# A change to a kernel

A Trainium2 kernel in Tile for eight cores. Each change is traced through the code before it is run; then its result is given, and at the end why.

## The inputs

From the reference program:

~~~python
D_MODEL = 1024
BATCH = 1
SEQ = 512
DEPTH = 2
GRID_W = 64
CTX_LEN = 256
RET_HEADS = 4
RET_DIM = 64
RET_W = RET_HEADS * RET_DIM
RET_CHUNK = 128
MLA_HEADS = 8
MLA_NOPE = 64
MLA_ROPE = 32
MLA_V = 64
MLA_Q_RANK = 256
MLA_KV_RANK = 128
MLA_W = MLA_HEADS * MLA_V
POOL_GROUPS = 4
POOL_WINDOWS = (2, 4, 8, 16)
POOL_W = D_MODEL - RET_W - MLA_W
POOL_GDIM = POOL_W // POOL_GROUPS
MIX_W = RET_W + MLA_W + POOL_W
IN_SIZES = (RET_W, RET_W, RET_W, RET_W, MLA_Q_RANK, MLA_KV_RANK, MLA_ROPE, POOL_W)
IN_W = sum(IN_SIZES)
D_FF = 4 * D_MODEL
Q_BLOCK = 128
ROPE_BASE = 10000.0
EPS = 1e-6
kernel_name = "hybrid_retention_mla_pool_dit"
_drawn_inputs = setup_float32
def setup_float32(seed: int = 0) -> dict:
    key = jax.random.key(0)
    ks = jax.random.split(key, 20)
    f32 = jnp.float32
    def nrm(k, shape, fan_in):
        return jax.random.normal(k, shape, f32) * (fan_in ** -0.5)
    def gain(k, shape):
        return 1.0 + 0.02 * jax.random.normal(k, shape, f32)
    base = 1.0 - 2.0 ** (-5.0 - jnp.arange(RET_HEADS, dtype=f32))
    logit = jnp.log(base) - jnp.log1p(-base)
    ret_decay_logit = jnp.broadcast_to(logit, (DEPTH, 2, RET_HEADS)) + 0.1 * jax.random.normal(ks[12], (DEPTH, 2, RET_HEADS), f32)
    return {
        "x": jax.random.normal(ks[0], (BATCH, SEQ, D_MODEL), f32),
        "c": jax.random.normal(ks[1], (BATCH, D_MODEL), f32),
        "ctx": jax.random.normal(ks[2], (BATCH, CTX_LEN, D_MODEL), f32),
        "c_ctx": jax.random.normal(ks[3], (D_MODEL,), f32),
        "w_ada": nrm(ks[4], (DEPTH, D_MODEL, 6 * D_MODEL), D_MODEL),
        "b_ada": 0.01 * jax.random.normal(ks[5], (DEPTH, 6 * D_MODEL), f32),
        "norm_mix": gain(ks[6], (DEPTH, D_MODEL)),
        "w_in": nrm(ks[7], (DEPTH, D_MODEL, IN_W), D_MODEL),
        "q_norm": gain(ks[8], (DEPTH, MLA_Q_RANK)),
        "w_uq": nrm(ks[9], (DEPTH, MLA_Q_RANK, MLA_HEADS * (MLA_NOPE + MLA_ROPE)), MLA_Q_RANK),
        "kv_norm": gain(ks[10], (DEPTH, MLA_KV_RANK)),
        "w_ukv": nrm(ks[11], (DEPTH, MLA_KV_RANK, MLA_HEADS * (MLA_NOPE + MLA_V)), MLA_KV_RANK),
        "ret_decay_logit": ret_decay_logit,
        "w_pool": nrm(ks[13], (DEPTH, POOL_GROUPS, POOL_GDIM, POOL_GDIM), POOL_GDIM),
        "pool_scale": 1.0 + 0.1 * jax.random.normal(ks[14], (DEPTH, POOL_W), f32),
        "w_out": nrm(ks[15], (DEPTH, MIX_W, D_MODEL), MIX_W),
        "norm_mlp": gain(ks[16], (DEPTH, D_MODEL)),
        "w_ff1": nrm(ks[17], (DEPTH, D_MODEL, D_FF), D_MODEL),
        "w_ff2": nrm(ks[18], (DEPTH, D_FF, D_MODEL), D_FF),
        "norm_final": gain(ks[19], (D_MODEL,)),
    }
def setup_float32(seed=0):
    import zlib
    import numpy as np
    out = dict(_drawn_inputs(seed))
    spreads = {}
    factors = {'norm_mix': 4.255, 'q_norm': 8.0, 'kv_norm': 8.0, 'norm_mlp': 2.839, 'norm_final': 2.899}
    for name, (base, spread) in spreads.items():
        noise = np.random.default_rng([zlib.crc32(name.encode()), seed]).standard_normal(out[name].shape)
        drawn = base * np.exp(spread * noise) if base else spread * noise
        out[name] = __import__('jax').numpy.asarray(drawn.astype(out[name].dtype))
    for name, factor in factors.items():
        out[name] = (out[name] * factor).astype(out[name].dtype)
    return out
def setup_inputs():
    return {k: jnp.asarray(v).astype(jnp.bfloat16) for k, v in setup_float32(0).items()}
~~~

## The kernel

This version passes the check below. Parts that the changes do not touch are left out, as marked.

~~~python
from contextlib import ExitStack
import numpy as np
import concourse.bass as bass
from concourse import mybir
from concourse.masks import make_identity
BF = mybir.dt.bfloat16
F32 = mybir.dt.float32
H16 = mybir.dt.float16
A = mybir.AluOpType
AF = mybir.ActivationFunctionType
X = mybir.AxisListType.X
EPS = 1e-6
def input_shard_spec():
    ax = ("core_a", "core_b", "hbm")
    return {
        "x": (None, ax, None),
        "ctx": (None, ax, None),
        "c": (None, ax),
        "c_ctx": (ax,),
        "w_ada": (None, ax, None),
        "w_ff1": (None, None, ax),
        "w_ff2": (None, ax, None),
    }
def _f16(a):
    return np.ascontiguousarray(a).astype(np.float16)
def _angles(dim):
    n = dim // 4
    inv = 10000.0 ** (-np.arange(n, dtype=np.float64) / n)
    t = np.arange(512)
    row, col = t // 64, t % 64
    return np.concatenate([row[:, None] * inv, col[:, None] * inv], axis=-1)
# ... lines 32 to 64 left out
def kernel(tc, ins, outs):
# ... lines 66 to 82 left out
    V, S, T, G, SP = nc.vector, nc.scalar, nc.tensor, nc.gpsimd, nc.sync
    sync_dep = mybir.DependencyInfo(mybir.DependencyClass.Sync, mybir.DependencyReason.DATA)
    pid = nc.partition_id()
    hf = pid // 4
    hd = pid % 4
    def after(i, *deps):
        for d in deps:
            tc.add_manual_dep(i.ins, d.ins.name, sync_dep, reason="pace")
        return i
    WARM = {3: 3}
    nps = [0]
    hot = [0]
    def heat(n):
        hot[0] = n
    def fill(t):
        n, hot[0] = hot[0], 0
        for _ in range(WARM.get(nps[0], 0) + n):
            T.matmul(t[:, 0:512], lhsT=wz[:, 0:128], rhs=wz[:], start=True, stop=True)
        nps[0] += 1
        return t
    def pA():
        return fill(psa.tile([128, 1024], F32, name=f"pA{nps[0]}_", tag="A"))
    def pB():
        return fill(psb.tile([128, 512], F32, name=f"pB{nps[0]}_", tag="B"))
    def st(shape, dt, name, l=""):
        return sb.tile(shape, dt, name=f"{name}{l}", tag=name)
    es.enter_context(tc.manual_schedule())
    rows1 = sb.tile([128, 128], BF, name="rows1")
    rows2 = sb.tile([14, 128], BF, name="rows2")
    crow = sb.tile([2, 128], BF, name="crow")
    ada = sb.tile([128, 6144], BF, name="ada")
    xt = sb.tile([96, 1024], BF, name="xt")
    wAg = sb.tile([128, 8, 256], BF, name="wAg")
    wAc = sb.tile([128, 8, 416], BF, name="wAc")
    wB = sb.tile([128, 8, 256], BF, name="wB")
    wuq = sb.tile([128, 2, 128], BF, name="wuq")
    wukv = sb.tile([128, 128], BF, name="wukv")
    wout = sb.tile([128, 8, 1024], BF, name="wout")
    w1 = sb.tile([128, 8, 512], BF, name="w1")
    w2 = sb.tile([128, 4, 1024], BF, name="w2")
    tabqk = sb.tile([128, 1024], H16, name="tabqk")
    tabq = sb.tile([128, 512], H16, name="tabq")
    tabk = sb.tile([128, 64], H16, name="tabk")
    perm = sb.tile([128, 128], H16, name="perm")
    band = sb.tile([128, 1280], H16, name="band")
    hbase = sb.tile([128, 2], F32, name="hbase")
    dec = sb.tile([1, 16], BF, name="dec")
    pscale = sb.tile([128, 2], BF, name="pscale")
    wpool = sb.tile([64, 2, 64], BF, name="wpool")
    def win(l):
        return ins["w_in"][l].rearrange("(k p) n -> p k n", p=128)
    def load_wac(l, k0, k1):
        return SP.dma_start(out=wAc[:, k0:k1], in_=win(l)[:, k0:k1, 1024:1440])
    def load_wag(l):
        return SP.dma_start(out=wAg[:], in_=win(l)[:, :, 768:1024])
    def load_wb(l, c, src):
        return SP.dma_start(out=wB[:, :, c:c + 64], in_=win(l)[:, :, bass.ds(hd * 64 + src, 64)])
    def load_small(l):
        src = ins["w_uq"][l].rearrange("(k p) n -> p k n", p=128)
        a = SP.dma_start(out=wuq[:, :, 0:96], in_=src[:, :, bass.ds(pid * 96, 96)])
        b = SP.dma_start(out=wukv[:], in_=ins["w_ukv"][l, :, bass.ds(pid * 128, 128)])
        return a, b
    def load_wout(l, i):
        src = ins["w_out"][l]
        if i < 2:
            return SP.dma_start(out=wout[0:64, 4 * i:4 * i + 4, :], in_=src[256 + 256 * i:512 + 256 * i, :].rearrange("(r p) n -> p r n", p=64))
        off = hf * 768 if i == 2 else 768 - hf * 768
        return SP.dma_start(out=wout[64:128, 4 * i - 8:4 * i - 4, :], in_=src[bass.ds(off, 256), :].rearrange("(r p) n -> p r n", p=64))
    def load_w1(l, k0, k1):
        return SP.dma_start(out=w1[:, k0:k1, :], in_=ins["w_ff1"][l].rearrange("(k p) n -> p k n", p=128)[:, k0:k1, :])
    def load_w2(l, k0, k1):
        return SP.dma_start(out=w2[:, k0:k1, :], in_=ins["w_ff2"][l].rearrange("(k p) n -> p k n", p=128)[:, k0:k1, :])
    def load_ada(l, j0, j1):
        return SP.dma_start(out=ada[:, j0 * 1024:j1 * 1024], in_=ins["w_ada"][l, :, j0 * 1024:j1 * 1024])
# ... lines 157 to 162 left out
    SP.dma_start(out=xt[64:96, :], in_=ins["ctx"][0])
    SP.dma_start(out=hbase[:], in_=d_base[bass.ds(pid, 1)].rearrange("o p n -> (o p) n"))
    SP.dma_start(out=rows1[0:96, :], in_=ins["b_ada"][:, :].rearrange("l (r p) -> (l r) p", p=128))
    SP.dma_start(out=rows1[96:112, :], in_=ins["norm_mix"][:, :].rearrange("l (r p) -> (l r) p", p=128))
    SP.dma_start(out=rows1[112:128, :], in_=ins["norm_mlp"][:, :].rearrange("l (r p) -> (l r) p", p=128))
    ident = sb.tile([128, 128], BF, name="ident")
    make_identity(nc, ident[:])
    eps = sb.tile([128, 1], F32, name="eps")
    V.memset(eps[:], EPS)
    wz = sb.tile([128, 512], BF, name="wz")
    V.memset(wz[:], 0.0)
    ones = {}
    for n in (1024, 256, 128, 64):
        ones[n] = sb.tile([128, 128], BF, name=f"ones{n}")
        V.memset(ones[n][:], 1.0 / n)
    one_row = sb.tile([1, 128], BF, name="one_row")
    V.memset(one_row[:], 1.0)
    mxz = sb.tile([128, 6, 97], H16, name="mxz")
    vv = sb.tile([128, 6, 128], H16, name="vv")
    mxa = sb.tile([128, 2, 4], F32, name="mxa")
    hL = sb.tile([128, 8, 512], H16, name="hL")
    hC = sb.tile([128, 8, 256], H16, name="hC")
    cL = sb.tile([128, 3, 512], H16, name="cL")
    cC = sb.tile([128, 3, 256], H16, name="cC")
    kf = sb.tile([128, 768], H16, name="kf")
    mixr = [sb.tile([128, 8, t], H16, name=f"mixr{t}") for t in (96, 64)]
    rcb = sb.tile([128, 8, 32], H16, name="rcb")
    rbc = [(mixr[1][:], rcb[:]), (mixr[0][:, :, 0:64], None)]
    LATP = ((0, 3), (3, 6), (6, 8))
    CTXP = ((0, 4), (4, 8))
    ffrL = [sb.tile([128, 8, (b - a) * 64], H16, name=f"ffrL{a}") for a, b in LATP]
    ffrC = [sb.tile([128, 8, (b - a) * 32], H16, name=f"ffrC{a}") for a, b in CTXP]
    modg = [sb.tile([128, 8, n], F32, name=f"modg{i}") for i, n in enumerate((32, 64, 96))]
    ofin = [wout[:, j, :].rearrange("p (b c) -> p b c", b=8) for j in range(4)]
    rcol = sb.tile([128, 1], F32, name="rcol")
    shared = [rcb[:], rcol[:], hL[:], hC[:], cL[:], cC[:], kf[64:96], wout[:]] + [t[:] for t in mixr + ffrL + ffrC + modg]
    io = sb.tile([128, 1280], H16, name="io")
    G.iota(io[:, 0:1024].rearrange("p (a b) -> p a b", a=4), [[-128, 4], [1, 256]], base=0, channel_multiplier=-1, allow_small_or_imprecise_dtypes=True)
    G.iota(io[:, 1024:1280].rearrange("p (a b) -> p a b", a=2), [[-128, 2], [1, 128]], base=0, channel_multiplier=-1, allow_small_or_imprecise_dtypes=True)
    iof = sb.tile([128, 512], H16, name="iof")
    G.iota(iof[:].rearrange("p (a b) -> p a b", a=2), [[-128, 2], [1, 256]], base=256, channel_multiplier=-1, allow_small_or_imprecise_dtypes=True)
    iob = sb.tile([128, 512], H16, name="iob")
# ... lines 205 to 210 left out
    def send(dst, src, repeat=None, rearrange=None, sync=None, sizes=None):
        s = sems.pop(0)
        inc = cc.remote_dma_broadcast_einops(dst, src, remote_sem=s, repeat=repeat, rearrange=rearrange, sizes=sizes)
        trig = cc.last_trigger
        cc.wait_inc(s, inc, acquire=[dst if sync is None else sync])
        return trig
    def send_tok(dst, src):
        n = dst.shape[2]
        return send(dst.rearrange("p k (r t) -> p k r t", r=8), src, repeat="R p k t -> S p k R t", sync=dst)
    pt = psb.tile([128, 144], BF, name="ptr", tag="B")
    T.transpose(pt[:, 142:144], crow[:], ident[0:2, 0:2])
    cT = sb.tile([128, 144], F32, name="cT")
    V.tensor_copy(cT[:, 142:144], pt[:, 142:144])
    cT2 = sb.tile([128, 14], F32, name="cT2")
    nfin = cT2[:, 0:8]
    sc = sb.tile([128, 2], F32, name="sc")
# ... lines 227 to 229 left out
    scb = sb.tile([128, 2], H16, name="scb")
    V.tensor_tensor(scb[:], sc[:], cT[:, 142:144], A.mult)
    modf = [sb.tile([128, 6, 8, 2], F32, name=f"modf{l}") for l in range(2)]
    ms_inst = []
    def mods_mm(j0, j1, act=False, dst=None):
        p = pB()
        n = (j1 - j0) * 16
        for m in range(j0 * 8, j1 * 8):
            o = (m - j0 * 8) * 2
            T.matmul(p[:, o:o + 2], lhsT=ada[:, m * 128:(m + 1) * 128], rhs=scb[:], start=True, stop=True)
        ms = st([128, n], F32, f"ms{n}") if dst is None else dst
        o = 0 if dst is None else j0 * 16
        ms_inst.append((S.copy if act else V.tensor_copy)(ms[:, o:o + n], p[:, 0:n]))
        return ms
    def mods_ag(dst, ms):
        return send(dst[:], ms[:], repeat="R p f -> S p R f")
    def mods_send(j0, j1, dst, act=False):
        return mods_ag(dst, mods_mm(j0, j1, act))
    def mods_recv(l, j0, j1, dst):
        mods_sum(l, j0, j1, dst)
        mods_bias(l, j0, j1)
    def mods_sum(l, j0, j1, dst):
        mv = modf[l][:, j0:j1].rearrange("p j k g -> p (j k g)")
        V.tensor_reduce(mv, dst[:].rearrange("p r c -> p c r"), axis=X, op=A.add)
    def mods_bias(l, j0, j1):
        n = (j1 - j0) * 16
        m3 = modf[l][:, j0:j1].rearrange("p j k g -> p (j k) g")
        bb = cT[:, 48 * l + j0 * 8:48 * l + j1 * 8].unsqueeze(2).to_broadcast([128, n // 2, 2])
        V.tensor_tensor(m3, m3, bb, A.add)
    def make_gain(l, j, c0, name):
        g = sb.tile([128, 8, 2], F32, name=name)
        nb = cT[:, c0:c0 + 8].unsqueeze(2).to_broadcast([128, 8, 2])
        V.scalar_tensor_tensor(g[:], modf[l][:, j], 1.0, nb, A.add, A.mult)
        return g
    TT = (64, 32)
    C0 = (0, 64)
    x = [sb.tile([128, 8, n], F32, name=f"x{n}") for n in TT]
    xg = [sb.tile([128, 8, n], F32, name=f"xg{n}") for n in TT]
    sq = [sb.tile([128, 8, n], BF, name=f"sq{n}") for n in TT]
    h = [sb.tile([128, 8, n], H16, name=f"h{n}") for n in TT]
    def build_lg():
        pd = pB()
        T.matmul(pd[:, 0:16], lhsT=one_row[:], rhs=dec[:], start=True, stop=True)
        V.tensor_copy(dsel[:].unsqueeze(2), pd[:, 0:16].rearrange("p (a h) -> p a h", h=4)[:, :, bass.ds(hd, 1)])
        S.activation(dab[:], dsel[:], AF.Abs)
        S.activation(dab[:], dab[:], AF.Exp, scale=-1.0)
        S.activation(dab[:], dab[:], AF.Ln, bias=1.0)
    def build_lg2():
        V.tensor_scalar(nlg[:], lg[:], -1.0, None, A.mult)
        V.tensor_scalar(lgb[:], lg[:], hbase[:, 0:1], None, A.mult)
        lgb1 = lgb[:].rearrange("p (l d) -> p l d", d=2)[:, :, 1]
        V.tensor_scalar(lgb1, lgb1, -1.0, None, A.mult)
    dsel = sb.tile([128, 4], F32, name="dsel")
    dab = sb.tile([128, 4], F32, name="dab")
    lg = sb.tile([128, 4], F32, name="lg")
    nlg = sb.tile([128, 4], F32, name="nlg")
    lgb = sb.tile([128, 4], F32, name="lgb")
    dpos = sb.tile([128, 1280], H16, name="dpos")
    def build_pos(op, dst):
        for lo, hi, c in ((0, 1024, 0), (1024, 1280, 1)):
            V.tensor_scalar(dst[:, lo:hi], io[:, lo:hi], hbase[:, c:c + 1], 0.0, A.add, op)
    D = [sb.tile([128, 1792], H16, name="D")] * 2
    E1 = sb.tile([128, 1280], H16, name="E1")
    E2 = sb.tile([128, 1280], H16, name="E2")
    E3 = sb.tile([128, 1024], H16, name="E3")
    def decay_exp_a(l):
        n = 1280 if l == 0 else 1024
        S.activation(E1[:, 0:n], dpos[:, 0:n], AF.Exp, scale=lg[:, 2 * l:2 * l + 1])
        S.activation(E2[:, 0:n], io[:, 0:n], AF.Exp, scale=nlg[:, 2 * l + 1:2 * l + 2])
    def decay_exp_b(l, part=0):
        if part == 0:
            S.activation(E3[:, 0:512], iof[:], AF.Exp, scale=lg[:, 2 * l:2 * l + 1], bias=lgb[:, 2 * l:2 * l + 1])
        else:
            S.activation(E3[:, 512:1024], iob[:], AF.Exp, scale=lg[:, 2 * l + 1:2 * l + 2], bias=lgb[:, 2 * l + 1:2 * l + 2])
    def decay_mul(l):
        e = G
        e.tensor_tensor(D[l][:, 0:1024], E1[:, 0:1024], E2[:, 0:1024], A.mult)
        if l == 0:
            e.tensor_tensor(D[l][:, 1536:1792], E1[:, 1024:1280], E2[:, 1024:1280], A.mult)
    def decay_add(l):
        G.tensor_tensor(D[l][:, 1024:1536], E3[:, 0:512], E3[:, 512:1024], A.add)
    mods_send(0, 2, modg[0])
    after(load_wac(0, 0, 4), ms_inst[0])
    load_wac(0, 4, 8)
    SP.dma_start(out=rows2[0:8, :], in_=ins["norm_final"][:].rearrange("(r p) -> r p", p=128))
# ... lines 315 to 317 left out
    load_wb(0, 64, 256)
    SP.dma_start(out=tabk[64:128, :], in_=d_kpe[bass.ds(pid, 1)].rearrange("o p n -> (o p) n"))
    px = psa.tile([128, 8, 64], BF, name="px", tag="A")
    px2 = psa.tile([128, 8, 32], BF, name="px2", tag="A")
# ... lines 322 to 326 left out
    def rstd0(g):
        c = slice(C0[g], C0[g] + TT[g])
        for k in range(8):
            T.matmul(pn[:, c], lhsT=ones[1024][:], rhs=sq[g][:, k, :], start=k == 0, stop=k == 7)
        S.activation(r0[g][:], pn[:, c], AF.Ln, bias=eps[:])
        S.activation(r0[g][:], r0[g][:], AF.Exp, scale=-0.5)
    def norm0(g):
        V.tensor_tensor(xg[g][:], x[g][:], r0[g][:].unsqueeze(1).to_broadcast([128, 8, TT[g]]), A.mult)
# ... lines 335 to 343 left out
    V.scalar_tensor_tensor(lg[:], dsel[:], 0.0, dab[:], A.min, A.subtract)
    mods_sum(0, 0, 2, modg[0])
    norm0(0)
    mods_bias(0, 0, 2)
    rstd0(1)
    def norm_sq(g, k0, k1, gain, eng=None):
        S.activation(sq[g][:, k0:k1], x[g][:, k0:k1], AF.Square)
        (eng or V).tensor_tensor(xg[g][:, k0:k1], x[g][:, k0:k1], gain[:, k0:k1, g:g + 1].to_broadcast([128, k1 - k0, TT[g]]), A.mult)
    def norm_sum(pn, g, k0, k1, off=None):
        o = C0[g] if off is None else off
        for k in range(k0, k1):
            T.matmul(pn[:, o:o + TT[g]], lhsT=ones[1024][:], rhs=sq[g][:, k, :], start=k == 0, stop=k == 7)
    def norm_rstd(pn, g, off=None):
        o = C0[g] if off is None else off
        r = st([128, TT[g]], F32, f"rn{g}")
        S.activation(r[:], pn[:, o:o + TT[g]], AF.Ln, bias=eps[:])
        S.activation(r[:], r[:], AF.Exp, scale=-0.5)
        return r
    def norm_apply(r, g, k0, k1, shift, out=True):
        shp = [128, k1 - k0, TT[g]]
        V.tensor_tensor(xg[g][:, k0:k1], xg[g][:, k0:k1], r[:].unsqueeze(1).to_broadcast(shp), A.mult)
        V.tensor_tensor(h[g][:, k0:k1], xg[g][:, k0:k1], shift[:, k0:k1, g:g + 1].to_broadcast(shp), A.add)
        dst = (hL, hC)[g]
        return send_tok(dst[:, k0:k1], h[g][:, k0:k1]) if out else None
    silug = sb.tile([128, 4, 96], H16, name="silug")
    def prep_weights(l):
        wk2 = st([128, 8, 64], BF, "wk2", l)
        V.tensor_copy(wk2[:, :, 0:32], wAc[:, :, 384:416])
        V.tensor_copy(wk2[:, :, 32:48], wAc[:, :, 400:416])
        V.tensor_copy(wk2[:, :, 48:64], wAc[:, :, 384:400])
        return wk2
    def prep_uq():
        V.tensor_copy(wuq[:, :, 96:112], wuq[:, :, 80:96])
        V.tensor_copy(wuq[:, :, 112:128], wuq[:, :, 64:80])
    def prep_vm0():
        wvm = sb.tile([128, 8], F32, name="wvm_0")
        wvt = sb.tile([128, 64], F32, name="wva", tag="xt")
        for k in range(4, 8):
            S.activation(wvt[:], wB[:, k, 128:192], AF.Copy, scale=1.0 / 64.0, accum_out=wvm[:, k:k + 1])
        buf = sb.tile([128, 4, 64], F32, name="wvt", tag="fsC4")
# ... lines 384 to 390 left out
    def prep_vm(l):
        wvm = st([128, 8], F32, "wvm", l)
        V.tensor_reduce(wvm[:], wB[:, :, 128:192], axis=X, op=A.add)
        V.tensor_scalar(wvm[:], wvm[:], 1.0 / 64.0, None, A.mult)
        return wvm
    def prep_v(l, wvm, eng):
        wvu = st([128, 8, 64], H16, "wvu", l)
        eng.tensor_tensor(wvu[:], wB[:, :, 128:192], wvm[:].unsqueeze(2).to_broadcast([128, 8, 64]), A.subtract)
        return wvu
    kt_inst = []
    wd = psa.tile([128, 1024], F32, name="wd", tag="A")
    def dum(n):
        for _ in range(n):
            T.matmul(wd[:, 0:512], lhsT=wz[:, 0:128], rhs=wz[:], start=True, stop=True)
# ... lines 405 to 410 left out
        def pk_mm(k0, k1):
            for k in range(k0, k1):
                T.matmul(pk[0:64, 0:n], lhsT=wk2[:, k, :], rhs=h[g][:, k, :], start=k == 0, stop=k == 7)
# ... lines 414 to 430 left out
    def own_stage(l, g, wk2):
        return own_red(l, g, own_mm(l, g, wk2))
# ... lines 433 to 460 left out
    def gate_stage(l):
        gate_act(l, gate_mm(l))
    def gate_mm(l):
        pg = pB()
        for i in range(2):
            for g in range(2 - l):
                for k in range(8):
                    T.matmul(pg[:, i * 128 + C0[g]:i * 128 + C0[g] + TT[g]], lhsT=wAg[:, k, i * 128:i * 128 + 128], rhs=h[g][:, k, :], start=k == 0, stop=k == 7)
        return pg
    def gate_act(l, pg):
        Tq = 96 if l == 0 else 64
        pgv = pg[:, 0:256].rearrange("p (i t) -> p i t", t=128)[:, :, 0:Tq]
        sg_ = st([128, 2, 96], F32, "sg", l)
        sg = sg_[:, :, 0:Tq]
        S.activation(sg, pgv, AF.Exp, scale=-1.0)
        S.activation(sg, sg, AF.Ln, bias=1.0)
        S.activation(sg, sg, AF.Exp, scale=-1.0)
        sv = silug[64:128, :, 0:Tq].rearrange("p (i e) t -> p e i t", e=2)
        for e in range(2):
            V.tensor_tensor(sv[:, e], pgv[e * 64:e * 64 + 64], sg[e * 64:e * 64 + 64], A.mult)
# ... lines 481 to 483 left out
    def qk_mm(M, k0, k1):
        if k0 == 0:
            M.qk = pB()
        for k in range(k0, k1):
            T.matmul(M.qk[:], lhsT=wB[:, k, 0:128], rhs=hL[:, k, :], start=k == 0, stop=k == 7)
    def qk_evac(M):
        l = M.l
        M.qks = st([128, 512], H16, "qks", l)
        S.copy(M.qks[:], M.qk[:])
        M.qh = st([64, 384], H16, "qh", l)
        M.kh = st([64, 768], H16, "kh", l)
    def qk_lat(M):
        qk_mm(M, 0, 8)
        qk_evac(M)
    def rope_a(M, eng=V):
        M.rt1 = st([128, 512], H16, "rt1", M.l)
        eng.tensor_tensor(M.rt1[:], M.qks[:], tabqk[:, 0:512], A.mult)
    def qk_rope(M):
        qk_perm(M)
        qk_rot(M)
    def qk_perm(M):
        M.pp = pp = pB()
        T.matmul(pp[:], lhsT=perm[:], rhs=M.qks[:], start=True, stop=True)
    def qk_rot(M):
        rt2 = st([128, 512], H16, "rt2", M.l)
        V.tensor_tensor(rt2[:], M.pp[:], tabqk[:, 512:1024], A.mult)
        M.rt2 = rt2
    def rope_b(M):
        rt1, rt2 = M.rt1, M.rt2
        V.tensor_tensor(M.qh[:, 0:256], rt1[0:64, bass.ds(hf * 256, 256)], rt2[0:64, bass.ds(hf * 256, 256)], A.add)
        V.tensor_tensor(M.kh[:, 0:512], rt1[64:128, :], rt2[64:128, :], A.add)
    def qk_ctx(M):
        qk = pB()
        for k in range(8):
            T.matmul(qk[:, 0:256], lhsT=wB[:, k, 0:128], rhs=hC[:, k, :], start=k == 0, stop=k == 7)
        S.copy(M.kh[:, 512:768], qk[64:128, 0:256])
        if M.l == 0:
            S.mul(M.qh[:, 256:384], qk[0:64, bass.ds(hf * 128, 128)], 0.125)
    def v_proj(M, t0, t1):
        vu = pB()
        for e, t in ((e, t) for e in range(2) for t in range(t0, t1)):
            for k in range(8):
                lt = hL[:, k, t * 128:t * 128 + 128] if t < 4 else hC[:, k, t * 128 - 512:t * 128 - 384]
                c = (t - t0) * 128 + (64 if e == 0 else 0)
                T.matmul(vu[:, c:c + 64], lhsT=lt, rhs=wB[:, k, 192:256] if e == 0 else M.wvu[:, k, :], start=k == 0, stop=k == 7)
        S.copy(M.vus[:, t0:t1], vu[:, 0:(t1 - t0) * 128].rearrange("p (a b) -> p a b", b=128))
    def mla_lat(M, mid=None):
# ... lines 531 to 539 left out
        for t in range(4):
            T.matmul(pv[:, t * 64:t * 64 + 64], lhsT=cL[:, 2, t * 128:t * 128 + 128], rhs=wukv[:, 64:128], start=True, stop=True)
        M.qf = st([128, 768], H16, "qf", l)
        qt = st([128, 512], H16, "qt", l)
        S.mul(M.qf[:, 0:512], qa[:], qscale)
        V.tensor_tensor(qt[64:128, :], M.qf[64:128, 0:512], tabq[64:128, :], A.mult)
        V.tensor_tensor(M.qf[64:96, 0:512], qt[64:96, :], qt[96:128, :], A.add)
        S.copy(kf[0:64, 0:512], kn[0:64, :])
        S.copy(vv[:, 0:4, 0:64], pv[:, 0:256].rearrange("p (a b) -> p a b", b=64))
    def mla_ctx(M):
        kn = pB()
        T.matmul(kn[0:64, 0:256], lhsT=wukv[:, 0:64], rhs=cC[:, 2, :], start=True, stop=True)
        S.copy(kf[0:64, 512:768], kn[0:64, 0:256])
        if M.l == 0:
            qa = pB()
            for m in range(2):
                T.matmul(qa[:, 0:256], lhsT=wuq[:, m, :], rhs=cC[:, m, :], start=m == 0, stop=m == 1)
            S.mul(M.qf[0:96, 512:768], qa[0:96, 0:256], qscale)
        pv = pB()
        for t in range(2):
            T.matmul(pv[:, t * 64:t * 64 + 64], lhsT=cC[:, 2, t * 128:t * 128 + 128], rhs=wukv[:, 64:128], start=True, stop=True)
        S.copy(vv[:, 4:6, 0:64], pv[:, 0:128].rearrange("p (a b) -> p a b", b=64))
    def mixview(t, l, lo, hi):
        Tq = 96 if l == 0 else 64
        return t[lo:hi, 0:4 * Tq].rearrange("p (r t) -> p r t", t=Tq)
    def pool_stage(M):
        l = M.l
        n = 384 if l == 0 else 256
        pp = pB()
        pv = mixview(pp, l, 0, 64)
        for t in range(4):
            T.matmul(pv[:, :, 0:64], lhsT=M.vus[:, t, 64:128], rhs=band[:, t * 256:t * 256 + 256].rearrange("p (r t) -> p r t", t=64), start=t == 0, stop=t == 3)
        if l == 0:
            for t in range(2):
                T.matmul(pv[:, :, 64:96], lhsT=M.vus[:, 4 + t, 64:128], rhs=band[:, 1024 + t * 128:1152 + t * 128].rearrange("p (r t) -> p r t", t=32), start=t == 0, stop=t == 1)
        pls = st([64, 384], H16, "pls", l)
        V.tensor_copy(pls[:, 0:n], pp[0:64, 0:n])
        if l == 0:
            V.tensor_copy(pscf[64:128, :], pscale[64:128, :])
        M.pls = pls
    def pool_out(M):
        l = M.l
        n = 384 if l == 0 else 256
        py = pB()
        T.matmul(py[64:128, 0:n], lhsT=wpool[:, l, :], rhs=M.pls[:, 0:n], start=True, stop=True)
        V.tensor_scalar(M.mix[64:128, bass.ds(4 - hf * 4, 4), :], mixview(py, l, 64, 128), pscf[64:128, l:l + 1], None, A.mult)
    def scores(M, t):
        s = pA()
        lq = M.qf[0:96, t * 128:t * 128 + 128]
        if t < 4:
            T.matmul(s[:, 0:512], lhsT=lq, rhs=kf[0:96, 0:512], start=True, stop=True)
            T.matmul(s[:, 512:768], lhsT=lq, rhs=kf[0:96, 512:768], start=True, stop=True)
        else:
            T.matmul(s[:, 0:256], lhsT=lq, rhs=kf[0:96, 512:768], start=True, stop=True)
        n = 768 if t < 4 else 256
        V.tensor_reduce(mxz[:, t, 96:97], s[:, 0:n], axis=X, op=A.max)
    def scores_lat(M, i):
        s = pA()
        for u in range(2):
            t = 2 * i + u
            T.matmul(s[:, u * 512:u * 512 + 512], lhsT=M.qf[0:96, t * 128:t * 128 + 128], rhs=kf[0:96, 0:512], start=True, stop=True)
        V.tensor_reduce(mxa[:, 0, 2 * i:2 * i + 2], s[:].rearrange("p (u k) -> p u k", u=2), axis=X, op=A.max)
    def scores_ctx(M, i):
        s = pB()
        for u in range(2):
            t = 2 * i + u
            T.matmul(s[:, u * 256:u * 256 + 256], lhsT=M.qf[0:96, t * 128:t * 128 + 128], rhs=kf[0:96, 512:768], start=True, stop=True)
        V.tensor_reduce(mxa[:, 1, 2 * i:2 * i + 2], s[:].rearrange("p (u k) -> p u k", u=2), axis=X, op=A.max)
        V.tensor_tensor(mxz[:, 2 * i:2 * i + 2, 96], mxa[:, 0, 2 * i:2 * i + 2], mxa[:, 1, 2 * i:2 * i + 2], A.max)
    def max_row(M, i):
        p = pB()
        for u in range(2):
            T.matmul(p[0:97, u * 128:u * 128 + 128], lhsT=mxz[:, 2 * i + u, :], rhs=ident[:], start=True, stop=True)
        S.mul(M.qf[96:97, i * 256:i * 256 + 256], p[96:97, 0:256], -1.0)
    def probs(M, i, jp):
        p = pB()
        for u in range(2):
            j = 2 * jp + u
            T.matmul(p[:, u * 256:u * 256 + 256], lhsT=kf[0:97, j * 128:j * 128 + 128], rhs=M.qf[0:97, i * 256:i * 256 + 256], start=True, stop=True)
        pv = p[:].rearrange("p (u q) -> p u q", u=2)
        if i < 2:
            S.activation(M.PT[i][:, 2 * jp:2 * jp + 2, :], pv, AF.Exp)
        else:
            S.activation(M.PTc[:], pv, AF.Exp)
    def pv_mm(M, i, mid=None):
        po = M.pos[i] = (pA() if i < 2 else pB())[:, 0:256]
        if i < 2:
            for t in range(6):
                if t == 4 and mid:
                    mid()
                T.matmul(po, lhsT=vv[:, t, :], rhs=M.PT[i][:, t, :], start=t == 0, stop=t == 5)
        else:
            for t in range(2):
                T.matmul(po, lhsT=vv[:, 4 + t, :], rhs=M.PTc[:, t, :], start=t == 0, stop=t == 1)
    def pv_ln(M, i):
        S.activation(M.rl[i][64:128, :], M.pos[i][64:128], AF.Ln)
    def pv_out(M, i):
        pv_ln(M, i)
        return pv_fin(M, i)
    def pv_fin(M, i):
        po = M.pos[i]
        rl = M.rl[i][64:128, :]
        S.activation(rl, rl, AF.Exp, scale=-1.0)
        if i < 2:
            dst, n = M.mix[0:64, 4 * i:4 * i + 4, 0:64], 64
        else:
            dst, n = M.mix[0:64, :, 64:96], 32
        return V.tensor_tensor(dst, po[0:64].rearrange("p (r t) -> p r t", t=n), rl.rearrange("p (r t) -> p r t", t=n), A.mult)
    def ret_scores(M, i):
        s = pB()
        if i < 3:
            for u in range(2):
                t = 2 * i + u
                T.matmul(s[:, u * 256:u * 256 + 256], lhsT=M.kh[:, t * 128:t * 128 + 128], rhs=M.qh[:, 0:256], start=True, stop=True)
            V.tensor_tensor(M.SA[:, i * 512:i * 512 + 512], s[:], D[M.l][:, i * 512:i * 512 + 512], A.mult)
        else:
            for u in range(2):
                T.matmul(s[:, u * 128:u * 128 + 128], lhsT=M.kh[:, 512 + u * 128:640 + u * 128], rhs=M.qh[:, 256:384], start=True, stop=True)
            V.tensor_tensor(M.SA[:, 1536:1792], s[:, 0:256], D[M.l][:, 1536:1792], A.mult)
    def ret_pv(M):
        L0 = M.l == 0
        M.pr = pr = pB()
        pv = mixview(pr, M.l, 64, 128)
        for t in range(6):
            T.matmul(pv[:, :, 0:64], lhsT=M.vus[:, t, 0:64], rhs=M.SA[:, t * 256:t * 256 + 256].rearrange("p (r t) -> p r t", t=64), start=t == 0, stop=t == 5)
        if L0:
            for t in range(2):
                T.matmul(pv[:, :, 64:96], lhsT=M.vus[:, 4 + t, 0:64], rhs=M.SA[:, 1536 + t * 128:1664 + t * 128].rearrange("p (r t) -> p r t", t=32), start=t == 0, stop=t == 1)
    def ret_sq(M):
        n, pr = 384 if M.l == 0 else 256, M.pr
        M.sqr = st([128, 384], BF, "sqr", M.l)
        S.activation(M.sqr[64:128, 0:n], pr[64:128, 0:n], AF.Square)
    def ret_out(M):
        ret_mm(M)
        ret_fin(M)
    def ret_mm(M):
        n = 384 if M.l == 0 else 256
        M.pw = pw = pB()
        T.matmul(pw[64:128, 0:n], lhsT=ones[64][64:128, 0:64], rhs=M.sqr[64:128, 0:n], start=True, stop=True)
    def ret_ln(M):
        n, pw = 384 if M.l == 0 else 256, M.pw
        M.rr = rr = st([128, 384], F32, "rr", M.l)
        S.activation(rr[64:128, 0:n], pw[64:128, 0:n], AF.Ln, bias=eps[64:128])
    def ret_fin(M):
        ret_ln(M)
        ret_end(M)
    def ret_end(M):
        n, rr = 384 if M.l == 0 else 256, M.rr
        S.activation(rr[64:128, 0:n], rr[64:128, 0:n], AF.Exp, scale=-0.5)
        mix, pr = M.mix, M.pr
        V.tensor_tensor(mix[64:128, bass.ds(hf * 4, 4), :], mixview(pr, M.l, 64, 128), mixview(rr, M.l, 64, 128), A.mult)
    def new_mix(l):
        M = Mix()
        M.l = l
        M.pos = {}
        M.mix = st([128, 8, 96 if l == 0 else 64], H16, f"mix{l}")
        M.vus = st([128, 6, 128], H16, "vus", l)
        M.PT = [st([128, 6, 256], H16, f"PT{i}", l) for i in range(2)]
        M.PTc = st([128, 2, 256], H16, "PTc", l) if l == 0 else None
        M.SA = st([128, 1792], H16, "SA", l)
        M.rl = [st([128, 256], F32, f"rl{i}", l) for i in range(3 - l)]
        return M
    def attend0(M, mods_a, mods_red, mods_b):
        scores(M, 0)
        scores(M, 1)
        rope_a(M)
        qk_ctx(M)
        qk_perm(M)
        scores(M, 2)
        max_row(M, 0)
        qk_rot(M)
        rope_b(M)
        heat(1)
        scores(M, 3)
        for jp in range(3):
            probs(M, 0, jp)
        decay_exp_b(0, 1)
        decay_add(0)
        v_proj(M, 0, 2)
        max_row(M, 1)
        ret_scores(M, 0)
        scores(M, 4)
        scores(M, 5)
        for jp in range(3):
            probs(M, 1, jp)
        v_proj(M, 2, 4)
        ret_scores(M, 1)
        max_row(M, 2)
        mods_a()
        probs(M, 2, 2)
        ret_scores(M, 2)
        ret_scores(M, 3)
        v_proj(M, 4, 6)
        pv_mm(M, 2)
        ret_pv(M)
        pool_stage(M)
        pv_out(M, 2)
        ret_sq(M)
        def ret_pool():
            ret_mm(M)
            pool_out(M)
        pv_mm(M, 0, ret_pool)
        ret_ln(M)
        pv_ln(M, 0)
        pv_mm(M, 1)
        mods_red()
        ret_end(M)
        send(mixr[0][64:128], M.mix[64:128], rearrange="R p S f -> S p R f")
        pv_fin(M, 0)
        trig = pv_out(M, 1)
        pg = gate_mm(0)
        send(mixr[0][0:64], M.mix[0:64], rearrange="R p S f -> S p R f")
        gain2, shf = mods_b()
        gate_act(0, pg)
        heat(6)
        return trig, gain2, ffn_bias(0, shf)
    def attend1(M):
        scores_ctx(M, 0)
        scores_ctx(M, 1)
        qk_perm(M)
        v_proj(M, 2, 3)
        max_row(M, 0)
        v_proj(M, 3, 4)
        qk_ctx(M)
        probs(M, 0, 0)
        max_row(M, 1)
        qk_rot(M)
        rope_b(M)
        probs(M, 0, 1)
        ret_scores(M, 0)
        probs(M, 0, 2)
        probs(M, 1, 0)
        ret_scores(M, 1)
        ret_scores(M, 2)
        probs(M, 1, 1)
        v_proj(M, 4, 6)
        probs(M, 1, 2)
        ret_pv(M)
        pool_stage(M)
        ret_sq(M)
        def ret_pool():
            ret_mm(M)
            pool_out(M)
        pv_mm(M, 0, ret_pool)
        ret_ln(M)
        pv_ln(M, 0)
        pv_mm(M, 1)
        ret_end(M)
        send(mixr[1][64:128], M.mix[64:128], rearrange="R p S f -> S p R f")
        pv_fin(M, 0)
        pv_ln(M, 1)
        pv_fin(M, 1)
        return send(mixr[1][0:64], M.mix[0:64], rearrange="R p S f -> S p R f")
    def out_proj(l, gain2):
        L0 = l == 0
        Tq = 96 if L0 else 64
        gs = (0, 1) if L0 else (0,)
        mr = mixr[l]
        V.tensor_tensor(mr[64:128, bass.ds(hf * 4, 4), :], mr[64:128, bass.ds(hf * 4, 4), :], silug[64:128, :, 0:Tq], A.mult)
        heat(0)
        for mp in range(4):
            po = pB()
            ks = slice(2 * mp, 2 * mp + 2)
            for u in range(2):
                m = 2 * mp + u
                for r in range(8):
                    T.matmul(po[:, u * 128:u * 128 + Tq], lhsT=wout[:, r, m * 128:m * 128 + 128], rhs=mr[:, r, :], start=r == 0, stop=r == 7)
            for g in gs:
                for u in range(2):
                    m = 2 * mp + u
                    V.scalar_tensor_tensor(x[g][:, m], po[:, u * 128 + C0[g]:u * 128 + C0[g] + TT[g]], modf[l][:, 2, m, g:g + 1], x[g][:, m], A.mult, A.add)
                eng = V if mp == 3 and g == 0 else G
                eng.tensor_tensor(h[g][:, ks], x[g][:, ks], gain2[:, ks, g:g + 1].to_broadcast([128, 2, TT[g]]), A.mult)
                if g == 0:
                    send_tok(hL[:, ks], h[0][:, ks])
                S.activation(sq[g][:, ks], x[g][:, ks], AF.Square)
    def ffn_norm(l):
        trig = None
        for g in range(2 - l):
            pn = pB()
            norm_sum(pn, g, 0, 8, off=0)
            r = st([128, TT[g]], F32, f"rn{g}")
            S.activation(r[:], pn[:, 0:TT[g]], AF.Ln, bias=eps[:])
            rh = st([128, TT[g]], H16, f"rh{g}", l)
            S.activation(rh[:], r[:], AF.Exp, scale=-0.5)
            send(rbc[l][g], rh[:], repeat="R p f -> S p R f", sync=rbc[l][g])
            if l == 0 and g == 0:
                trig = send_tok(hC[:], h[1][:])
        return trig
    def bias_shift(l, eng=V):
        shf = st([128, 8, 2], H16, "shf", l)
        eng.tensor_copy(shf[:], modf[l][:, 3])
        return shf
    def ffn_bias(l, shf):
        p = pB()
        for m in range(4):
            for k in range(8):
                T.matmul(p[:, 2 * m:2 * m + 2], lhsT=w1[:, k, m * 128:m * 128 + 128], rhs=shf[:, k, :], start=k == 0, stop=k == 7)
        b = st([128, 8], F32, "b16", l)
        S.mul(b[:], p[:, 0:8], 1.0 / 16.0)
        return b
    def ffn_scale(l, m, g, p):
        t = st([128, 512], H16, ("rt1", "rt2")[m % 2], f"_f{l}{m}{g}")
        tv = t[:, 0:8 * TT[g]]
        V.tensor_tensor(tv.rearrange("p (r t) -> p r t", r=8), p.rearrange("p (r t) -> p r t", r=8), rbc[l][g], A.mult)
        return tv
    def relu2a(act, m, g, p, b):
        c = slice(0, 512) if g == 0 else slice(512, 768)
        t = ffn_scale(0, m, g, p)
        S.activation(act[:, m, c], t, AF.Relu, scale=1.0 / 16.0, bias=b[:, 2 * m + g:2 * m + g + 1])
    def relu2b(act, m, g):
        c = slice(0, 512) if g == 0 else slice(512, 768)
        V.tensor_tensor(act[:, m, c], act[:, m, c], act[:, m, c], A.mult)
    def w1_piece(act, m, g, b):
        w1_mm(act, m, g, b)
        relu2b(act, m, g)
    def w1_mm(act, m, g, b):
        p = pB()
        n, src = (512, hL) if g == 0 else (256, hC)
        for k in range(8):
            T.matmul(p[:, 0:n], lhsT=w1[:, k, m * 128:m * 128 + 128], rhs=src[:, k, :], start=k == 0, stop=k == 7)
        relu2a(act, m, g, p[:, 0:n], b)
    def w1_head(l):
        pa = pA()
        trig = None
        if l:
            ffn_norm(l)
        for k in range(8):
            for m in range(2):
                T.matmul(pa[:, m * 512:m * 512 + 512], lhsT=w1[:, k, m * 128:m * 128 + 128], rhs=hL[:, k, :], start=k == 0, stop=k == 7)
            if k == 1 and l == 0:
                trig = ffn_norm(l)
                mods_mm(0, 2, dst=ms_next)
        return pa, trig
    def w2_piece(rhs, n, m, dst, scale, alt):
        p = pB()
        for k in range(4):
            T.matmul(p[:, 0:n], lhsT=w2[:, k, m * 128:m * 128 + 128], rhs=rhs(k), start=k == 0, stop=k == 3)
        pv = p[:, 0:n].rearrange("p (r t) -> p r t", r=8)
        if alt:
            return V.tensor_scalar(dst, pv, scale, None, A.mult)
        return S.activation(dst, pv, AF.Copy, scale=scale)
    def ff_send(dst, src):
        return send(dst, src.rearrange("p r m t -> p r (m t)"), rearrange="R p S f -> S p R f")
    def preadd(fr):
        V.tensor_tensor(fr[:, 0:4], fr[:, 0:4], fr[:, 4:8], A.add)
    def ff_reduce(fr, g, a, b, n, tok, m=8):
        pz = pA()
        for r in range(m):
            T.matmul(pz[:, 0:(b - a) * n], lhsT=ident[:], rhs=fr[:, r, :], start=r == 0, stop=r == m - 1)
        xv = x[g][:, a:b, tok:tok + n]
        V.tensor_tensor(xv, pz[:, 0:(b - a) * n].rearrange("p (m t) -> p m t", t=n), xv, A.add)
    def scale2(l):
        g2s = st([128, 8, 2], F32, "g2s", l)
        V.tensor_scalar(g2s[:], modf[l][:, 5], 256.0, None, A.mult)
        return g2s
    def ffn0(g2s, pa, fb):
        act = st([128, 4, 768], H16, "act", 0)
        M = new_mix(1)
        decay_exp_a(1)
        for m in range(2):
            relu2a(act, m, 0, pa[:, m * 512:m * 512 + 512], fb)
        decay_mul(1)
        w1_mm(act, 2, 0, fb)
        relu2b(act, 0, 0)
        relu2b(act, 1, 0)
        w1_mm(act, 3, 0, fb)
        mods_mm(2, 6, dst=ms_next)
        mods_ag(modg[2], ms_next)
        after(load_wb(1, 128, 512), ms_inst[-1])
        load_wb(1, 192, 1440)
        load_wac(1, 0, 8)
# ... lines 912 to 914 left out
        relu2b(act, 2, 0)
        w1_mm(act, 0, 1, fb)
        relu2b(act, 3, 0)
        w1_mm(act, 1, 1, fb)
        relu2b(act, 0, 1)
        w1_mm(act, 2, 1, fb)
        relu2b(act, 1, 1)
        w1_mm(act, 3, 1, fb)
        relu2b(act, 2, 1)
        relu2b(act, 3, 1)
        fsL = [st([128, 8, b - a, 64], H16, f"fsL{a}") for a, b in LATP]
        fsC = [st([128, 8, b - a, 32], H16, f"fsC{a}") for a, b in CTXP]
        cin = lambda k: act[:, k, 512:768]
        def ctx_w2(m):
            q = m // 4
            w2_piece(cin, 256, m, fsC[q][:, :, m - 4 * q], g2s[:, m, 1:2], False)
            if m % 4 == 3:
                ff_send(ffrC[q][:], fsC[q][:])
        pi = 0
        for m in range(8):
            a, b = LATP[pi]
            ev = w2_piece(lambda k: act[:, k, 0:512], 512, m, fsL[pi][:, :, m - a], g2s[:, m, 0:1], m in (1, 3, 5))
            if m == b - 1:
                trig_l = ff_send(ffrL[pi][:], fsL[pi][:])
                pi += 1
            if m == 2:
                after(load_w1(1, 0, 4), ev)
            if m == 7:
                after(load_w1(1, 4, 8), ev)
                load_wag(1)
            if m == 0:
                decay_exp_b(1, 0)
            if m == 1:
                mods_recv(1, 0, 6, modg[2])
                gain = make_gain(1, 1, 104, "gain1_1")
                gain_2 = make_gain(1, 4, 120, "gain2_1")
# ... lines 951 to 994 left out
        qk_mm(M, 2, 4)
        mla_lat(M, lambda: qk_mm(M, 4, 6))
        trig = own_stage(1, 1, wk2)
        send_tok(hC[:], h[1][:])
        scores_lat(M, 0)
# ... lines 1000 to 1005 left out
        v_proj(M, 1, 2)
        return M, trig, gain_2
    def ffn1_prep():
        g2row = sb.tile([128, 1024], F32, name="g2row", tag="wAg")
        for hh in range(2):
            p = pB()
            for bb in range(4):
                T.matmul(p[:, bb * 128:bb * 128 + 128], lhsT=g2r[:, 4 * hh + bb:4 * hh + bb + 1].to_broadcast([128, 128]), rhs=identh[:], start=True, stop=True)
            S.copy(g2row[:, hh * 512:hh * 512 + 512], p[:])
        p = pB()
        T.transpose(p[:, 0:128], nftf[:].rearrange("p k t -> p (k t)"), ident32[:])
        nft = sb.tile([128, 128], F32, name="nft")
        S.copy(nft[:], p[:, 0:128])
        return g2row, nft
    def ffn1(b, g2row, nft):
        act = st([128, 4, 768], H16, "act", 1)
        def relu_a(m, p):
            tj = ffn_scale(1, m, 0, p).rearrange("p (s j t) -> p s j t", s=8, j=4)
            av = act[:, m, 0:512].rearrange("p (j s t) -> p s j t", j=4, s=8)
            S.activation(av, tj, AF.Relu, scale=1.0 / 16.0, bias=b[:, 2 * m:2 * m + 1])
        def relu_b(m):
            av = act[:, m, 0:512]
            V.tensor_tensor(av, av, av, A.mult)
        xf = sb.tile([128, 4, 8, 16], F32, name="xf")
# ... lines 1030 to 1046 left out
        xr = sb.tile([128, 512], F32, name="xr")
        S.copy(xr[:], px[:])
        fs = [sb.tile([128, 1024], H16, name=f"fsF{j}", tag=("fsL0", "fsL3", "fsL6", "fsC0")[j]) for j in range(4)]
# ... lines 1050 to 1052 left out
        def w2m(p, j, hh, ks, mid=None):
            for k in ks:
                if mid and k == 3:
                    mid()
                T.matmul(p[:], lhsT=act[:, k, j * 128:j * 128 + 128], rhs=w2[:, k, hh * 512:hh * 512 + 512], start=k == 0, stop=k == 3)
            return p
        def w2t(j, hh, p=None, mid=None):
            p = w2m(pB(), j, hh, range(4), mid) if p is None else w2m(p, j, hh, (3,))
            c = slice(hh * 512, hh * 512 + 512)
            V.tensor_tensor(fs[j][:, c], p[:], g2row[:, c], A.mult)
            if j == 3:
                send_cols(c)
            elif hh == 1:
                send(fr[j], fs[j][:], rearrange="R (S t) f -> S (R t) f", sizes={"t": 16})
        def send_cols(c):
            send(fr[3][:, c], fs[3][:, c], rearrange="R (S t) f -> S (R t) f", sizes={"t": 16}, sync=fr[3][:, c])
        def w2q(q):
            p = pB()
            c = slice(q * 256, q * 256 + 256)
            for k in range(4):
                T.matmul(p[:, 0:256], lhsT=act[:, k, 384:512], rhs=w2[:, k, c], start=k == 0, stop=k == 3)
            V.tensor_tensor(fs[3][:, c], p[:, 0:256], g2row[:, c], A.mult)
            send_cols(c)
        zp = {}
        def red_x(j):
            zp[j] = z = pA()
            T.matmul(z[:, 0:128], lhsT=ident32[:], rhs=xr[:, j * 128:j * 128 + 128], start=True, stop=False)
        def red(j):
            red_mm(j, 0, 8)
            red_sq(j)
        def red_mm(j, b0, b1):
            if b0 == 0 and j < 3:
                zp[j] = pA()
            z = zp[j]
            for b in range(b0, b1):
                T.matmul(z[:, 0:128], lhsT=sel[:, 112 - 16 * b:240 - 16 * b], rhs=fr[j][:, b * 128:b * 128 + 128], start=b == 0 and j < 3, stop=b == 7)
        trig3 = []
        def red_sq(j):
            z = zp[j]
            ss = st([128, 1], F32, f"ss{j}")
            s2 = st([128, 128], F32, f"s2{j % 2}")
            xt_[j] = sb.tile([128, 128], F32 if j < 3 else H16, name=f"xt{j}")
            if j == 3:
                V.tensor_tensor(xt_[j][:], z[:, 0:128], nft[:], A.mult)
                send(raw.rearrange("p (b c) -> p b c", b=8), xt_[3][:], repeat="R (b t) c -> S (R t) b c", sizes={"t": 16}, sync=raw)
            else:
                V.tensor_tensor(xt_[j][:], z[:, 0:128], xr[:, j * 128:j * 128 + 128], A.add)
            S.activation(s2[:], z[:, 0:128] if j == 3 else xt_[j][:], AF.Square, accum_out=ss[:])
            zs[j] = ss
        def rstd_ln(j):
            z = pB()
            T.matmul(z[:, 0:1], lhsT=avg[:], rhs=zs[j][:], start=True, stop=True)
            r = st([128, 1], F32, f"rf{j}")
            S.activation(r[:], z[:, 0:1], AF.Ln, bias=eps[:])
            return r
        def rstd_exp(r):
            trig3[:] = [S.activation(r[:], r[:], AF.Exp, scale=-0.5)]
            return r
        def rstd(j):
            return rstd_exp(rstd_ln(j))
        raw = hL[:, 0:2, :].rearrange("p a t -> p (a t)")
        def fin(j, r):
            fo = st([128, 128], BF, f"fo{j}")
            V.scalar_tensor_tensor(fo[:], xt_[j][:], r, nft[:], A.mult, A.mult)
            send(ofin[j], fo[:], repeat="R (b t) c -> S (R t) b c", sizes={"t": 16})
        def fin_last():
            r = rstd(3)
            send(rcol[:], r[0:16, :], repeat="R t c -> S (R t) c")
            V.tensor_scalar(wout[:, 3, 0:640], raw[:, 0:640], rcol[:], None, A.mult)
            S.activation(wout[:, 3, 640:1024], raw[:, 640:1024], AF.Copy, scale=rcol[:])
        ph = [w2m(pB(), j, hh, range(3)) for j, hh in ((0, 0), (0, 1), (1, 0))]
        w2t(0, 0, ph[0])
        w2t(0, 1, ph[1])
        w2t(1, 0, ph[2])
        w2t(1, 1)
        w2t(2, 0)
        red(0)
        rs = {}
        w2t(2, 1)
        r0 = rstd(0)
        red(1)
        fin(0, r0[:])
        w2t(3, 0)
        r1 = rstd(1)
        w2q(2)
        w2q(3)
        fin(1, r1[:])
        red(2)
        red_x(3)
        red_mm(3, 0, 8)
        r2 = rstd_ln(2)
        red_sq(3)
        rstd_exp(r2)
        fin(2, r2[:])
        fin_last()
        ov = outs[0][0].rearrange("(r j t) n -> j r t n", j=4, t=16)
        for j in range(4):
            i = SP.dma_start(out=ov[j], in_=wout[:, j, :])
            if j == 1:
                after(i, trig3[0])
    pscf = sb.tile([128, 2], F32, name="pscf")
    gain1 = make_gain(0, 1, 96, "gain1_0")
    def affine(eng, g, k):
        gk, sk = gain1[:, k, g:g + 1], modf[0][:, 0, k, g:g + 1]
        if eng is S:
            S.activation(h[g][:, k], xg[g][:, k], AF.Identity, scale=gk, bias=sk)
        else:
            eng.tensor_scalar(h[g][:, k], xg[g][:, k], gk, sk, A.mult, A.add)
    def affine_v(g, k0, k1):
        shp = [128, k1 - k0, TT[g]]
        V.tensor_tensor(xg[g][:, k0:k1], xg[g][:, k0:k1], gain1[:, k0:k1, g:g + 1].to_broadcast(shp), A.mult)
        V.tensor_tensor(h[g][:, k0:k1], xg[g][:, k0:k1], modf[0][:, 0, k0:k1, g:g + 1].to_broadcast(shp), A.add)
    affine(G, 0, 6)
    affine(S, 0, 4)
    affine(S, 0, 5)
    affine_v(0, 0, 4)
    trig_h = send_tok(hL[:, 0:4], h[0][:, 0:4])
    affine(V, 0, 7)
    send_tok(hL[:, 4:8], h[0][:, 4:8])
    S.activation(E1[:], dpos[:], AF.Exp, scale=lg[:, 0:1])
    V.tensor_copy(x[1][:], px2[:])
    wk2 = prep_weights(0)
    norm0(1)
    affine_v(1, 0, 8)
    build_pos(A.min, io)
    after(load_small(0)[0], trig_h)
    SP.dma_start(out=tabq[64:128, :], in_=d_q[:, :])
    SP.dma_start(out=perm[:], in_=d_perm[:, :])
    parts = own_mm(0, 0, wk2)
    pt2 = psb.tile([128, 14], BF, name="ptr2", tag="B")
    T.transpose(pt2[:], rows2[:], ident[0:14, 0:14])
    S.copy(cT2[:], pt2[:])
    trig_c = own_red(0, 0, parts, build_lg2)
    dum(1)
    trig_c = own_stage(0, 1, wk2)
    after(load_wb(0, 128, 512), trig_c)
    SP.dma_start(out=tabqk[:], in_=d_qk[:, :])
    load_wb(0, 192, 1440)
    prep_uq()
    M = new_mix(0)
    S.activation(E2[:], io[:], AF.Exp, scale=nlg[:, 1:2])
    decay_mul(0)
    send_tok(hC[:], h[1][:])
    qk_mm(M, 0, 6)
    mla_lat(M)
    qk_mm(M, 6, 8)
    mla_ctx(M)
    qk_evac(M)
    decay_exp_b(0, 0)
    M.wvu = prep_v(0, prep_vm0(), G)
    load_ada(0, 2, 4)
    load_ada(0, 4, 6)
    SP.dma_start(out=band[:], in_=d_band[bass.ds(pid, 1)].rearrange("o p n -> (o p) n"))
    load_wag(0)
    for l in range(2):
        SP.dma_start(out=pscale[64:128, l:l + 1], in_=ins["pool_scale"][l, bass.ds(hd * 64, 64)].unsqueeze(1))
        SP.dma_start(out=wpool[:, l, :], in_=ins["w_pool"][l, bass.ds(hd, 1)].rearrange("o p n -> (o p) n"))
    load_w1(0, 0, 8)
    load_wout(0, 0)
    sel = sb.tile([128, 240], H16, name="sel")
    avg = sb.tile([128, 128], F32, name="avg")
    ident32 = sb.tile([128, 128], F32, name="ident32")
    identh = sb.tile([128, 128], H16, name="identh")
    def mods_a():
        mods_send(2, 6, modg[1], True)
        load_wout(0, 1)
        after(load_wout(0, 2), ms_inst[-1])
        load_wout(0, 3)
    def mods_b():
        mods_bias(0, 2, 6)
        return make_gain(0, 4, 112, "gain2_0"), bias_shift(0)
    ms_next = sb.tile([128, 96], F32, name="ms96")
    trig_mix, gain2, fb = attend0(M, mods_a, lambda: mods_sum(0, 2, 6, modg[1]), mods_b)
    after(load_ada(1, 0, 2), trig_mix)
    out_proj(0, gain2)
    pa, trig_h2 = w1_head(0)
    after(load_ada(1, 2, 4), trig_h2)
    load_ada(1, 4, 6)
    load_w2(0, 0, 2)
    load_w2(0, 2, 4)
    G.tensor_copy(ident32[:], ident[:])
    G.tensor_copy(identh[:], ident[:])
    M, trig, gain2 = ffn0(scale2(0), pa, fb)
    after(load_wout(1, 0), trig)
    for i in range(1, 4):
        load_wout(1, i)
    load_w2(1, 0, 4)
    g2r = sb.tile([128, 8], H16, name="g2r")
    G.tensor_scalar(g2r[:], modf[1][:, 5, :, 0], 256.0, None, A.mult)
    shf = bias_shift(1, G)
    nftf = sb.tile([128, 8, 16], F32, name="nftf")
    G.tensor_copy(nftf[:], nfin.unsqueeze(2).to_broadcast([128, 8, 16]))
    attend1(M)
    heat(4)
    b1 = ffn_bias(1, shf)
    prep = ffn1_prep()
    out_proj(1, gain2)
    ffn1(b1, *prep)
    es.close()
~~~

## The check

Each version is built for the chip and then run in the instruction-level simulator with its race detector on. The run must end, and the outputs must be finite and agree with the reference within bounds. A version can fail by a data race, a semaphore race, a deadlock, NaN or inf, wrong values, a read of memory that it has not written, or a refusal by the build. The simulator fills memory that was never written with NaN and refuses most reads of bytes that still belong to an earlier tile. Tile gives a tile its slot at its first write; tiles of one tag take their slots in the order in which the code first writes them, while other ready work may be reordered; a deadlock over slots is found when the kernel is built.

## Change 1, to the kernel above

~~~diff
--- before.py
+++ after.py
@@ -687,7 +687,7 @@
         n, rr = 384 if M.l == 0 else 256, M.rr
         S.activation(rr[64:128, 0:n], rr[64:128, 0:n], AF.Exp, scale=-0.5)
         mix, pr = M.mix, M.pr
-        V.tensor_tensor(mix[64:128, bass.ds(hf * 4, 4), :], mixview(pr, M.l, 64, 128), mixview(rr, M.l, 64, 128), A.mult)
+        return V.tensor_tensor(mix[64:128, bass.ds(hf * 4, 4), :], mixview(pr, M.l, 64, 128), mixview(rr, M.l, 64, 128), A.mult)
     def new_mix(l):
         M = Mix()
         M.l = l
@@ -743,7 +743,7 @@
         pv_ln(M, 0)
         pv_mm(M, 1)
         mods_red()
-        ret_end(M)
+        trig_r = ret_end(M)
         send(mixr[0][64:128], M.mix[64:128], rearrange="R p S f -> S p R f")
         pv_fin(M, 0)
         trig = pv_out(M, 1)
@@ -752,7 +752,7 @@
         gain2, shf = mods_b()
         gate_act(0, pg)
         heat(6)
-        return trig, gain2, ffn_bias(0, shf)
+        return trig_r, trig, gain2, ffn_bias(0, shf)
     def attend1(M):
         scores_ctx(M, 0)
         scores_ctx(M, 1)
@@ -1207,7 +1207,7 @@
     for l in range(2):
         SP.dma_start(out=pscale[64:128, l:l + 1], in_=ins["pool_scale"][l, bass.ds(hd * 64, 64)].unsqueeze(1))
         SP.dma_start(out=wpool[:, l, :], in_=ins["w_pool"][l, bass.ds(hd, 1)].rearrange("o p n -> (o p) n"))
-    load_w1(0, 0, 8)
+    load_w1(0, 0, 4)
     load_wout(0, 0)
     sel = sb.tile([128, 240], H16, name="sel")
     avg = sb.tile([128, 128], F32, name="avg")
@@ -1222,7 +1222,8 @@
         mods_bias(0, 2, 6)
         return make_gain(0, 4, 112, "gain2_0"), bias_shift(0)
     ms_next = sb.tile([128, 96], F32, name="ms96")
-    trig_mix, gain2, fb = attend0(M, mods_a, lambda: mods_sum(0, 2, 6, modg[1]), mods_b)
+    trig_ret, trig_mix, gain2, fb = attend0(M, mods_a, lambda: mods_sum(0, 2, 6, modg[1]), mods_b)
+    after(load_w1(0, 4, 8), trig_ret)
     after(load_ada(1, 0, 2), trig_mix)
     out_proj(0, gain2)
     pa, trig_h2 = w1_head(0)
~~~

### Trace

1. The diff, hunk by hunk.
 - `ret_end` now returns its last `V.tensor_tensor`, which writes `M.mix[64:128]`.
 - `attend0` binds that to `trig_r`.
 - `attend0` returns four values instead of three.
 - `load_w1(0, 0, 8)` becomes `load_w1(0, 0, 4)`, so SP fills `w1[:, 0:4, :]` there.
 - The caller unpacks four values, then issues `after(load_w1(0, 4, 8), trig_ret)`, filling `w1[:, 4:8, :]`. No pool tag, PSUM bank or hand-placed semaphore changes.

2. Return values. `ret_end(M)` is called in `attend0`, in `attend1` (result ignored) and through `ret_fin` (ignored). `attend0` has one printed caller, which unpacks `trig_ret, trig_mix, gain2, fb` in the order `trig_r, trig, gain2, ffn_bias(0, shf)`. Names and counts match. `after` uses `i.ins` and `d.ins.name`; `trig_r` is a V instruction, the same kind of object as the `trig` returned by `pv_out`. This closes.

3. Does the split cover the same bytes? The tile is `w1 = sb.tile([128, 8, 512], BF)`. `load_w1(l, k0, k1)` writes `w1[:, k0:k1, :]` from the matching k slice of `w_ff1`. Ranges 0:4 and 4:8 together make 0:8, each half 4*512*2 = 4096 bytes per partition. The coverage is whole once both loads have landed.

4. Can the new edge form a cycle? The new SP load waits for `trig_r`, which is traced earlier, inside `attend0`. SP's queue ahead of it holds `load_wout(0, 1)`, `after(load_wout(0, 2), ms_inst[-1])` and `load_wout(0, 3)` from `mods_a`, all traced before `ret_end`; `ms_inst[-1]` is an S copy in `mods_mm` that needs `ada` loads issued still earlier. The next SP load waits for `trig_mix`, also traced earlier. Every printed edge points backward, so no cycle shows.

5. Who reads `w1[:, 4:8]` for layer 0, and is every read after the second load? The printed readers are `w1_head(0)` and `w1_mm`, both called after the unpacking line, and `ffn_bias`. The first two follow the load in program order, so the tracked read-after-write dependency makes them wait on it.

6. `ffn_bias(0, shf)` needs its own look. It stands in `return trig_r, trig, gain2, ffn_bias(0, shf)`, so Python evaluates it before `attend0` returns. The line `after(load_w1(0, 4, 8), trig_ret)` runs only after the return. The trace order is therefore `load_w1(0, 0, 4)`, the `attend0` instructions, the `ffn_bias` matmuls, then `load_w1(0, 4, 8)`.

7. Running the loop: `for m in range(4)`, `for k in range(8)`, `lhsT=w1[:, k, m * 128:m * 128 + 128]`.
 - m=0, k=0: reads `w1[:, 0, 0:128]`, written by the first half load.
 - m=0, k=3: reads `w1[:, 3, 0:128]`, also written.
 - m=0, k=4: reads `w1[:, 4, 0:128]`, which no traced instruction has written.
 - m=3, k=7: reads `w1[:, 7, 384:512]`, unwritten too.
 Sixteen of the 32 matmuls read unwritten weights.

8. Could another writer have filled those bytes? The printed loads of `w1` are the two in this diff, plus `load_w1(1, 0, 4)` and `load_w1(1, 4, 8)` inside `ffn0`, which is called later. No printed memset touches `w1`, and it is absent from `shared`. Parts of the kernel are left out, but before the change the single `load_w1(0, 0, 8)` supplied this data. The tile itself has a slot, given at its first write by the 0:4 load, so the read is of an allocated but partly unwritten tile.

9. Could scheduling put the load ahead of the read? The trace has the read first, so the dependency between them is write-after-read: the load must wait for the `ffn_bias` matmuls. `after` adds a wait on `trig_r` only and cannot turn that order round. The kernel also enters `tc.manual_schedule()`. The stale read is ordered, so it is no race; it is simply early on every schedule.

10. What follows the read. Unwritten memory holds NaN in the simulator. The k=4 product would be accumulated into `p[:, 0:2]`, `S.mul(b[:], p[:, 0:8], 1.0 / 16.0)` would carry it into `fb`, and `relu2a` uses `fb` as bias for layer 0. NaN is thus a consequence of the unwritten read, met after it.

11. Ranking. The return plumbing, coverage and waits of the later readers hold. The certain fault is the m=0, k=4 matmul of `ffn_bias(0, shf)` reading `w1[:, 4, 0:128]` before its load. The forecast is failure by a read of never-written memory; the nearest alternative label is the NaN that it would spread.

Verdict before the run: it reads memory that it has not written, or goes out of bounds (chance of passing: 3 in 100).

### Result

The version read memory that it had not written, or went out of bounds.

~~~text
concourse.bass_interp.WorkerFailure: Worker process crashed during simulation: 2 (exit code 1), 3 (exit code 1), 4 (exit code 1), 7 (exit code 1), 8 (exit code 1)
Worker 2 raised RuntimeError: Attempt to read data for sbuf tensor w1_123 (id: 17) accessed memory that's uninitialized
(The other workers' errors are in this exception's `raised`, and on stderr.)
~~~

## Trying a fix

Step 7, with the trace order of step 6, found it. The message's uninitialized sbuf tensor w1_123 (id: 17), reported by worker 2, is `w1`, whose k = 4 to 7 `ffn_bias(0, shf)` reads first. A repair has to place that call after `load_w1(0, 4, 8)`.

~~~diff
--- before.py
+++ after.py
@@ -753,5 +753,5 @@
         gate_act(0, pg)
         heat(6)
-        return trig_r, trig, gain2, ffn_bias(0, shf)
+        return trig_r, trig, gain2, shf
     def attend1(M):
         scores_ctx(M, 0)
@@ -1223,6 +1223,7 @@
         return make_gain(0, 4, 112, "gain2_0"), bias_shift(0)
     ms_next = sb.tile([128, 96], F32, name="ms96")
-    trig_ret, trig_mix, gain2, fb = attend0(M, mods_a, lambda: mods_sum(0, 2, 6, modg[1]), mods_b)
+    trig_ret, trig_mix, gain2, shf = attend0(M, mods_a, lambda: mods_sum(0, 2, 6, modg[1]), mods_b)
     after(load_w1(0, 4, 8), trig_ret)
+    fb = ffn_bias(0, shf)
     after(load_ada(1, 0, 2), trig_mix)
     out_proj(0, gain2)
~~~

Both halves of `w1` are now written before `ffn_bias` reads them, so its matmuls wait for the loads. The load waits only for `trig_ret`, which needs nothing from `ffn_bias`, so no cycle arises. `heat(6)` still meets the same `pB()`, and the PSUM tile order is unchanged. The remaining risk is a fault hidden behind the early read, in left-out lines or in the later exchange; the change alters nothing there, so a pass is very likely. Chance of passing: 94 in 100.

The patched version passed the check.

The run confirms the order: both halves of `w1` are traced before `ffn_bias(0, shf)`. This cures the fault and keeps the split; no chip ran it. The bias matmuls, and the matmuls of `out_proj` behind them, now wait for the late half. "The load waits only for `trig_ret`" is too narrow: on SP it also stands behind loads such as `after(load_wout(0, 2), ms_inst[-1])`. Issuing the load inside `attend0`, after `ret_end(M)`, looks possible too.

## Why change 1 failed

Tile makes a read wait for the writes traced before it; `after` adds a wait to the load and cannot move it before an earlier-traced read. The trace order here comes from Python evaluation order in the code. Before the change, `load_w1(0, 0, 8)` filled all eight planes ahead of `attend0`.

A chip would be expected to give wrong values (not run): the matmuls would take leftover SBUF bytes as weights.

The trace in hindsight. The forecast of the trace was right. Steps 6 and 7 decided it, and they hold.

Step 8 admits that parts are left out; the result settles that no unseen line had filled all the bytes that were read. Step 10, on NaN reaching `fb`, is not run, because the simulator stopped at the read. Step 9's order, write after read, agrees with the message but is not named by it. The trace named no second fault, and the patched version showed none.

To carry over. When part of a load is moved after a function call, check every read of that tile made inside the call, including calls evaluated in its return expression. A manual dependency delays the load and does not place it before a read already traced.
